# A change to a kernel

A Trainium2 kernel in Tile for eight cores. Each change is traced through the code before it is run; then its result is given, and at the end why.

## The inputs

From the reference program:

~~~python
D_MODEL = 1024
BATCH = 1
SEQ = 512
DEPTH = 2
GRID_W = 64
CTX_LEN = 256
N_MIXERS = 2
N_HEADS = 16
QK_NOPE_DIM = 64
QK_ROPE_DIM = 32
V_HEAD_DIM = 64
Q_LORA_RANK = 512
KV_LORA_RANK = 256
ROPE_THETA = 10000.0
Q_BLOCK = 128
CONV_WIDTH = 31
N_EXPERTS = 64
TOP_K = 6
N_GROUPS = 8
TOPK_GROUPS = 4
EXPERT_DIM = 256
SHARED_DIM = 256
ROUTED_SCALE = 2.5
EXPERT_BLOCK = 128
NORM_EPS = 1e-6
kernel_name = "hybrid_mla_conformer_moe_dit"
_drawn_inputs = setup_float32
def setup_float32(seed: int = 0) -> dict:
    key = jax.random.key(0)
    ks = iter(jax.random.split(key, 40))
    f32 = jnp.float32
    D = D_MODEL
    n_mla = (DEPTH + N_MIXERS - 1) // N_MIXERS
    n_conv = DEPTH // N_MIXERS
    def nrm(shape, scale):
        return jax.random.normal(next(ks), shape, f32) * scale
    def gain(shape):
        return 1.0 + nrm(shape, 0.1)
    return {
        "x": nrm((BATCH, SEQ, D), 1.0),
        "c": nrm((BATCH, D), 1.0),
        "ctx": nrm((BATCH, CTX_LEN, D), 1.0),
        "c_ctx": nrm((D,), 1.0),
        "mod_w": nrm((DEPTH, D, 6 * D), 0.5 * D ** -0.5),
        "mod_b": nrm((DEPTH, 6 * D), 0.02),
        "norm_mix_w": gain((DEPTH, D)),
        "norm_ffn_w": gain((DEPTH, D)),
        "mla_wq_a": nrm((n_mla, D, Q_LORA_RANK), D ** -0.5),
        "mla_q_norm": gain((n_mla, Q_LORA_RANK)),
        "mla_wq_b": nrm((n_mla, Q_LORA_RANK, N_HEADS * (QK_NOPE_DIM + QK_ROPE_DIM)), Q_LORA_RANK ** -0.5),
        "mla_wkv_a": nrm((n_mla, D, KV_LORA_RANK + QK_ROPE_DIM), D ** -0.5),
        "mla_kv_norm": gain((n_mla, KV_LORA_RANK)),
        "mla_wkv_b": nrm((n_mla, KV_LORA_RANK, N_HEADS * (QK_NOPE_DIM + V_HEAD_DIM)), KV_LORA_RANK ** -0.5),
        "mla_wo": nrm((n_mla, N_HEADS * V_HEAD_DIM, D), (N_HEADS * V_HEAD_DIM) ** -0.5),
        "conv_pw1_w": nrm((n_conv, D, 2 * D), D ** -0.5),
        "conv_pw1_b": nrm((n_conv, 2 * D), 0.02),
        "conv_dw_w": nrm((n_conv, CONV_WIDTH, D), CONV_WIDTH ** -0.5),
        "conv_dw_b": nrm((n_conv, D), 0.02),
        "conv_norm_w": gain((n_conv, D)),
        "conv_norm_b": nrm((n_conv, D), 0.02),
        "conv_pw2_w": nrm((n_conv, D, D), D ** -0.5),
        "conv_pw2_b": nrm((n_conv, D), 0.02),
        "router_w": nrm((DEPTH, D, N_EXPERTS), D ** -0.5),
        "router_bias": nrm((DEPTH, N_EXPERTS), 0.01),
        "exp_w1": nrm((DEPTH, N_EXPERTS, D, EXPERT_DIM), D ** -0.5),
        "exp_w3": nrm((DEPTH, N_EXPERTS, D, EXPERT_DIM), D ** -0.5),
        "exp_w2": nrm((DEPTH, N_EXPERTS, EXPERT_DIM, D), EXPERT_DIM ** -0.5),
        "shared_w1": nrm((DEPTH, D, SHARED_DIM), D ** -0.5),
        "shared_w3": nrm((DEPTH, D, SHARED_DIM), D ** -0.5),
        "shared_w2": nrm((DEPTH, SHARED_DIM, D), SHARED_DIM ** -0.5),
        "final_norm_w": gain((D,)),
    }
def setup_float32(seed=0):
    import zlib
    import numpy as np
    out = dict(_drawn_inputs(seed))
    spreads = {}
    factors = {'conv_pw1_b': 4.622, 'conv_dw_b': 3.816, 'conv_norm_b': 4.478, 'conv_pw2_b': 3.299}
    for name, (base, spread) in spreads.items():
        noise = np.random.default_rng([zlib.crc32(name.encode()), seed]).standard_normal(out[name].shape)
        drawn = base * np.exp(spread * noise) if base else spread * noise
        out[name] = __import__('jax').numpy.asarray(drawn.astype(out[name].dtype))
    for name, factor in factors.items():
        out[name] = (out[name] * factor).astype(out[name].dtype)
    return out
def setup_inputs():
    return {k: jnp.asarray(v).astype(jnp.bfloat16) for k, v in setup_float32(0).items()}
~~~

## The kernel

This version passes the check below. Parts that the changes do not touch are left out, as marked.

~~~python
import numpy as np
import ml_dtypes
from concourse import mybir
import concourse.bass as bass
ALL8 = ("core_a", "core_b", "hbm")
BF = mybir.dt.bfloat16
F32 = mybir.dt.float32
I32 = mybir.dt.int32
ACT = mybir.ActivationFunctionType
OP = mybir.AluOpType
AX = mybir.AxisListType
RG = [list(range(8))]
EPS = 1e-6
PT = 22
def input_shard_spec():
    return {
        "x": (None, ALL8, None),
        "ctx": (None, ALL8, None),
        "mod_w": (None, None, ALL8),
        "mod_b": (None, ALL8),
        "mla_wq_b": (None, None, ALL8),
        "mla_wkv_b": (None, None, ALL8),
        "exp_w1": (None, ALL8, None, None),
        "exp_w3": (None, ALL8, None, None),
        "exp_w2": (None, ALL8, None, None),
        "conv_dw_w": (None, None, ALL8),
        "conv_dw_b": (None, ALL8),
    }
def _consts():
    ident = np.eye(128, dtype=np.float32)
    sel = np.zeros((128, 4, 64), np.float32)
    for P in range(128):
# ... lines 33 to 35 left out
    col = np.tile(np.arange(64, dtype=np.float32), 8)
# ... lines 37 to 40 left out
    scale = 96.0 ** -0.5
# ... lines 42 to 48 left out
    iota = np.tile(np.arange(1, 129, dtype=np.float32), (128, 1))
    big = np.concatenate([ident, sel.reshape(128, 256), tri, iota, qtab, qtab2], axis=1)
    return big.astype(ml_dtypes.bfloat16)
def _ktab():
    row = np.repeat(np.arange(8, dtype=np.float32), 64)
    col = np.tile(np.arange(64, dtype=np.float32), 8)
    inv = (10000.0 ** (-np.arange(0, 16, 2, dtype=np.float32) / 16)).astype(np.float32)
    ar, ac = row[:, None] * inv, col[:, None] * inv
    ang = np.concatenate([ar, ar, ac, ac], axis=-1).astype(np.float32)
    sgn = np.where(np.arange(32) % 16 < 8, -1.0, 1.0).astype(np.float32)
    t = np.zeros((8, 96, 64), np.float32)
    t[:, 0:64, 0:32] = np.cos(ang).reshape(8, 64, 32)
    t[:, 0:64, 32:64] = (np.sin(ang) * sgn).reshape(8, 64, 32)
    t[:, 64:96, 0:32] = 1.0
    return t.reshape(768, 64)
def kernel(tc, ins, outs):
    nc = tc.nc
    from contextlib import ExitStack
    with ExitStack() as es:
        _body(tc, nc, ins, outs, es)
def _body(tc, nc, ins, outs, es):
    V, S, G, T, SP = nc.vector, nc.scalar, nc.gpsimd, nc.tensor, nc.sync
    perm = es.enter_context(tc.sbuf_pool(name="perm", bufs=1))
    cur = [perm]
    stack = []
    def phase(name):
        if stack:
            stack.pop().close()
        from contextlib import ExitStack
        e = ExitStack()
        cur[0] = e.enter_context(tc.sbuf_pool(name=name, bufs=1, reuse_waits="tile"))
        stack.append(e)
    wpool = es.enter_context(tc.sbuf_pool(name="wexp", bufs=6))
    pp = es.enter_context(tc.psum_pool(name="ps", bufs=4))
    def sb(shape, dt, name, tag=None, bufs=None, p=None):
        return (p or cur[0]).tile(list(shape), dt, name=name, tag=tag or name, bufs=bufs or 1)
    def big(name):
        return pp.tile([128, 1024], F32, name=name, tag="big", bufs=2)
    def mid(shape, dt, name):
        return pp.tile(list(shape), dt, name=name, tag="mid", bufs=4)
# ... lines 89 to 91 left out
    def after(dma, *ops):
        for op in ops:
            tc.add_manual_dep(dma.ins, op.ins.name,
                              mybir.DependencyInfo(mybir.DependencyClass.Sync, mybir.DependencyReason.DATA),
                              reason="load order")
        return dma
    def rows(ap1d):
        return ap1d.rearrange("(n c) -> n c", c=128)
    def rows2(ap2d):
        return ap2d.rearrange("l (n c) -> (l n) c", c=128)
# ... lines 102 to 117 left out
    modw = []
    for l in range(2):
        t = sb([128, 8, 768], BF, f"modw{l}", tag="modw", p=perm)
        modw.append(t)
    def load_modw(l, *gate):
        src = ins["mod_w"][l].rearrange("(k p) n -> p k n", p=128)
        for k in range(0, 8, 4):
            after(SP.dma_start(out=modw[l][:, k:k + 4, :], in_=src[:, k:k + 4, :]), *gate)
    load_modw(0)
    ident = kc[:, 0:128]
    sel = kc[:, 128:384].rearrange("p (q m) -> p q m", q=4)
    tri = kc[:, 384:512]
    iota1 = kc[:, 512:640]
# ... lines 131 to 136 left out
    wqb = sb([128, 4, 2, 128], BF, "wqb")
# ... lines 138 to 140 left out
    wo = sb([128, 8, 1024], BF, "wo", p=perm)
    def load_att(*gate):
        wqsrc = ins["mla_wq_b"][0].rearrange("(k p) (h n) -> p k h n", p=128, h=2)
        b1 = ins["conv_pw1_b"][0].rearrange("(s n) -> s n", s=2)
        for o, i_ in ((wqa[:], ins["mla_wq_a"][0].rearrange("(k p) n -> p k n", p=128)),
                      (ktl[:], kten[bass.ds(pid * 96, 96), :]),
                      *((wkvb[:, :, s_, h, :], ins["mla_wkv_b"][0].rearrange("(k p) (h s n) -> p k h s n", p=128, h=2, s=2)[:, :, h, s_, :])
                        for s_ in range(2) for h in range(2)),
                      (wqb[:, :, 0, 0:96], wqsrc[:, :, 0, :]),
                      (wqb[:, :, 1, 64:128], wqsrc[:, :, 1, 0:64]),
# ... lines 151 to 161 left out
    for l in range(2):
# ... lines 163 to 167 left out
        shw.append((w1, w3, w2)); rwt.append(rw); rbias.append(rb)
    def load_shared(l, *gate):
        w1, w3, w2 = shw[l]
        for o, i_ in ((w1[:], ins["shared_w1"][l].rearrange("(k p) n -> p k n", p=128)),
                      (w3[:], ins["shared_w3"][l].rearrange("(k p) n -> p k n", p=128)),
                      (w2[:], ins["shared_w2"][l].rearrange("(k p) n -> p k n", p=128))):
            after(SP.dma_start(out=o, in_=i_), *gate)
    def load_expert(l, e, *gate):
        w1 = wpool.tile([128, 8, 256], BF, name=f"ew1_{l}_{e}", tag="ew1")
        w3 = wpool.tile([128, 8, 256], BF, name=f"ew3_{l}_{e}", tag="ew3")
        w2 = wpool.tile([128, 2, 1024], BF, name=f"ew2_{l}_{e}", tag="ew2")
        for t, n in ((w1, "exp_w1"), (w3, "exp_w3"), (w2, "exp_w2")):
            after(SP.dma_start(out=t[:], in_=ins[n][l, e].rearrange("(k p) n -> p k n", p=128)), *gate)
        return w1, w3, w2
    identf = sb([128, 128], F32, "identf", p=perm)
    V.tensor_copy(identf[:], ident)
    negh = sb([128, 1], F32, "negh", p=perm)
    ones_f = sb([128, 1], F32, "ones_f", p=perm)
    G.memset(ones_f[:], 1.0)
    G.memset(negh[:], -0.5)
    ones_c = sb([128, 128], BF, "ones_c", p=perm)
    G.memset(ones_c[:], 1.0 / 1024)
    ones1 = sb([1, 64], BF, "ones1", p=perm)
    G.memset(ones1[:], 1.0)
    def rstd_of(ss, n, D, name):
        t = sb([n, 1], F32, name + "_t", tag="rs_t", bufs=2)
        V.tensor_scalar(t[:], ss, 1.0 / D, EPS, op0=OP.mult, op1=OP.add)
        r = sb([n, 1], F32, name + "_r", tag="rs_r", bufs=2)
        G.tensor_tensor(r[:], t[:], negh[0:n, :], op=OP.pow)
        return r
    def rms_rstd(src, n, D, name):
        junk = sb([n, D], BF, name + "_j", tag="junk")
        ss = sb([n, 1], F32, name + "_s", tag="rs_s", bufs=2)
        S.activation(junk[:], src, ACT.Square, accum_out=ss[:])
        return rstd_of(ss[:], n, D, name)
    def resid(half_ps, g, xprev, name):
        xn = sb([64, 1024], F32, name, tag="xs", bufs=2, p=perm)
        ssq = sb([64, 2], F32, name + "_q", tag="ssq", bufs=2, p=perm)
        junk = sb([64, 1024], BF, name + "_k", tag="junk")
        for n in range(2):
            o, c_ = half_ps(n), slice(n * 512, n * 512 + 512)
            V.tensor_tensor(xn[:, c_], o, g[:, c_], op=OP.mult)
            V.tensor_tensor(xn[:, c_], xn[:, c_], xprev[:, c_], op=OP.add)
            S.activation(junk[:, c_], xn[:, c_], ACT.Square, scale=1.0 / 32.0, accum_out=ssq[:, n:n + 1])
        return xn, ssq
    def rstd_ms(ssq, name):
        t = sb([64, 1], F32, name + "_t", tag="rs_t", bufs=2)
        V.tensor_scalar(t[:], ssq[:, 0:1], ssq[:, 1:2], EPS, op0=OP.add, op1=OP.add)
        r = sb([64, 1], F32, name + "_r", tag="rs_r", bufs=2)
        G.tensor_tensor(r[:], t[:], negh[0:64, :], op=OP.pow)
        return r
# ... lines 219 to 253 left out
    def mv(l, chunk, v=0):
        return mods[l][:, chunk * 8:(chunk + 1) * 8, v]
    def scale_of(l, chunk, wcol, name, v=0):
        t = sb([128, 8], F32, name, tag="sc", bufs=3, p=perm)
        V.scalar_tensor_tensor(t[:], mv(l, chunk, v), 1.0, vT[:, wcol:wcol + 8], op0=OP.add, op1=OP.mult)
        return t
    gates = {}
    def do_gate(l, i, *gate):
        gI = sb([128, 8, 128], BF, f"gI{l}{i}", tag="gI")
        after(G.tensor_tensor(gI[:], ident.unsqueeze(1).to_broadcast([128, 8, 128]),
                              mv(l, (2, 5)[i]).unsqueeze(2).to_broadcast([128, 8, 128]), op=OP.mult), *gate)
        g = sb([64, 1024], BF, f"gate{l}{i}", tag="gate", bufs=3, p=perm)
        for h in range(2):
            ps = mid([64, 512], F32, f"gps{l}{i}{h}")
            T.matmul(ps[:], ones64[:], gI[:, 4 * h:4 * h + 4, :], start=True, stop=True)
            S.activation(g[:, h * 512:(h + 1) * 512], ps[:], ACT.Copy)
        gates[l, i] = g
    def spin(out, rhs, n, *gate):
        m, w = out.shape[0], out.shape[1]
        for i in range(n):
            after(T.matmul(out, ident[:, 0:m], rhs[:, 0:w], start=True, stop=True), *(gate if i == 0 else ()))
# ... lines 275 to 284 left out
    hps = pp.tile([128, 8, 96], BF, name="hps", tag="big", bufs=2)
    for k in range(8):
        T.transpose(hps[:, k, :], xh[:, k * 128:(k + 1) * 128], ident[0:96, 0:96])
    s1x = scale_of(0, 1, 28, "s1x", 0)
    s1c = scale_of(0, 1, 28, "s1c", 1)
# ... lines 290 to 292 left out
    for (a, b, sc_, v) in ((0, 64, s1x, 0), (64, 96, s1c, 1)):
        n = b - a
        V.tensor_tensor(hTf[:, :, a:b], hps[:, :, a:b], sc_[:].unsqueeze(2).to_broadcast([128, 8, n]), op=OP.mult)
        V.tensor_tensor(hT[:, :, a:b], hTf[:, :, a:b], mv(0, 0, v).unsqueeze(2).to_broadcast([128, 8, n]), op=OP.add)
    load_modw(1, got_mod[0])
    for half in (0, 1):
        o, i_ = 8 * half, 8 * (1 - half)
        S.activation(wkva[:, :, 288:320].rearrange("p k (b n) -> p k b n", b=2)[:, :, :, o:o + 8],
                     wkva[:, :, 256:288].rearrange("p k (b n) -> p k b n", b=2)[:, :, :, i_:i_ + 8], ACT.Copy)
        for h, pe in ((0, 64), (1, 0)):
            G.tensor_copy(wqb[:, :, h, pe + 32:pe + 64].rearrange("p k (b n) -> p k b n", b=2)[:, :, :, o:o + 8],
                          wqb[:, :, h, pe:pe + 32].rearrange("p k (b n) -> p k b n", b=2)[:, :, :, i_:i_ + 8])
    kvps = mid([96, 320], F32, "kvps")
    spin(kvps[:], modw[0][:, 0, :], 12, got_mod[0])
    for k in range(8):
        got_kv = T.matmul(kvps[:], hT[:, k, :], wkva[:, k, :], start=(k == 0), stop=(k == 7))
    qps = mid([64, 512], F32, "qps")
    for k in range(8):
        after(T.matmul(qps[:], hT[:, k, 0:64], wqa[:, k, :], start=(k == 0), stop=(k == 7)), *([got_kv] if k == 0 else []))
    rkv = rms_rstd(kvps[:, 0:256], 96, 256, "nkv")
    rq = rms_rstd(qps[:], 64, 512, "nq")
    ckv = sb([96, 384], BF, "ckv")
    V.tensor_scalar(ckv[:, 0:256], kvps[:, 0:256], rkv[:], None, op0=OP.mult)
    kk = sb([96, 64], F32, "kk")
    V.tensor_tensor(kk[:], kvps[:, 256:320], ktl[:], op=OP.mult)
    V.tensor_tensor(ckv[:, 256:384].rearrange("p (d c) -> p d c", d=4), kk[:, 0:32].unsqueeze(1).to_broadcast([96, 4, 32]),
                    kk[:, 32:64].unsqueeze(1).to_broadcast([96, 4, 32]), op=OP.add)
    lat = sb([128, 544], BF, "lat")
    tps = mid([128, 3, 96], BF, "tps")
    for k in range(3):
        T.transpose(tps[:, k, :], ckv[:, k * 128:(k + 1) * 128], ident[0:96, 0:96])
    for k in range(2):
        V.tensor_scalar(lat[:, 256 + 96 * k:352 + 96 * k], tps[:, k, :], vT[:, 48 + k:49 + k], None, op0=OP.mult)
# ... lines 326 to 329 left out
    for k in range(4):
        T.transpose(tq[:, k, :], cq[:, k * 128:(k + 1) * 128], ident[0:64, 0:64])
    got_q = V.tensor_tensor(lat[:, 0:256].rearrange("p (k t) -> p k t", k=4), tq[:],
                    vT[:, 44:48].unsqueeze(2).to_broadcast([128, 4, 64]), op=OP.mult)
    latA = sb([128, 8, 544], BF, "latA")
    with tc.collective(replica_groups=RG, shared_outs=[latA[:]], sems=2) as cc:
        r1, r2 = cc.sems
        cc.remote_dma_broadcast_einops(latA[:, :, 256:544], lat[:, 256:544], remote_sem=r1, repeat="R p f -> S p R f")
        cc.remote_dma_broadcast_einops(latA[:, :, 0:256], lat[:, 0:256], remote_sem=r2, repeat="R p f -> S p R f")
        cc.wait_inc(r1, 16, acquire=[latA[:, :, 256:544]])
        cc.wait_inc(r2, 16, acquire=[latA[:, :, 0:256]])
    def ckvT(k):
        return latA[:, :, 256 + 96 * k:352 + 96 * k]
# ... lines 343 to 347 left out
        after(SP.dma_start(out=rwt[l][:], in_=ins["router_w"][l].rearrange("(k p) n -> p k n", p=128)), got_lat)
        after(SP.dma_start(out=rbias[l][:], in_=ins["router_bias"][l:l + 1, :].to_broadcast([64, 64])), got_lat)
    after(SP.dma_start(out=wo[:], in_=ins["mla_wo"][0].rearrange("(k p) n -> p k n", p=128)), got_lat)
# ... lines 351 to 354 left out
    for half in range(2):
# ... lines 356 to 385 left out
    O = sb([128, 4, 128], BF, "O")
    def scores(h, qi):
        sp = big(f"sp{h}{qi}")
        for half in range(2):
            T.matmul(sp[:, half * 512:half * 512 + 384], qT[h][:, qi * 128:(qi + 1) * 128],
                     kT[h][:, half * 384:(half + 1) * 384], start=True, stop=True)
        spv = sp[:].rearrange("p (a b) -> p a b", a=2)[:, :, 0:384]
        nm = sb([128, 1], F32, f"nm{h}{qi}", tag="nm", bufs=3)
        V.tensor_reduce(nm[:], spv, axis=AX.XY, op=OP.max, negate=True)
        P = sb([128, 768], BF, f"P{h}{qi}", tag="P", bufs=3)
        sm = sb([128, 1], F32, f"sm{h}{qi}", tag="sm", bufs=3)
        S.activation(P[:].rearrange("p (a b) -> p a b", a=2), spv, ACT.Exp, bias=nm[:], accum_out=sm[:])
        return P, sm
# ... lines 399 to 411 left out
    def do_bias(l):
        ps = mid([64, 64], F32, f"bps{l}")
        for k in range(8):
            T.matmul(ps[:], mv(l, 3)[:, k:k + 1].to_broadcast([128, 64]), rwf[l][:, k, :], start=(k == 0), stop=(k == 7))
        t = sb([64, 64], F32, f"bR{l}", p=perm)
        V.tensor_copy(t[:], ps[:])
        u_ = sb([64, 64], F32, f"rb5{l}", p=perm)
        V.tensor_scalar(u_[:], rbias[l][:], 0.5, None, op0=OP.add)
        return t, u_
# ... lines 421 to 442 left out
    for qi in range(4):
        T.transpose(ot[:, qi, :], O[:, qi, :], ident)
    oT = sb([128, 8, 64], BF, "oT")
    got_o = V.tensor_copy(oT[:].rearrange("p s t -> p (s t)"), ot[:].rearrange("p q t -> p (q t)"))
    aT = sb([128, 8, 64], BF, "aT")
    with tc.collective(replica_groups=RG, shared_outs=[aT[:]], sems=1) as cc:
        (r,) = cc.sems
        cc.remote_dma_broadcast_einops(aT[:], oT[:], remote_sem=r, rearrange="R p S f -> S p R f")
        cc.wait_inc(r, 16, acquire=[aT[:]])
    aps = big("aps")
    spin(aps[0:64, 0:512], wo[:, 0, :], 4, got_o)
    def wo_half(n):
        o = aps[0:64, n * 512:(n + 1) * 512]
        for k in range(8):
            T.matmul(o, aT[:, k, :], wo[:, k, n * 512:(n + 1) * 512], start=(k == 0), stop=(k == 7))
        return o
    got_att = V.tensor_copy(sb([1, 1], BF, "aflag")[:], aT[0:1, 0, 0:1])
    ex0 += [load_expert(0, e, got_att) for e in range(2, 5)]
    xq = resid(wo_half, gates[0, 0], xt[0:64, :], "xa0")
    phase("moe0")
    got_hi = [None]
    def norm_T(xs_, ssq, l, sccol_chunk, shchunk, wcol, name, router=None):
        ps = mid([128, 8, 64], F32, name + "_ps")
        for k in range(8):
            T.transpose(ps[:, k, :], xs_[:, k * 128:(k + 1) * 128], identf[0:64, 0:64])
        sc_ = scale_of(l, sccol_chunk, wcol, name + "_sc")
        rs = rstd_ms(ssq, name)
        hsc = sb([128, 8, 64], F32, name + "_hs", tag="hsc")
        V.tensor_tensor(hsc[:], ps[:], sc_[:].unsqueeze(2).to_broadcast([128, 8, 64]), op=OP.mult)
        extra = router(hsc, rs) if router is not None else None
        rp = mid([128, 64], F32, name + "_rp")
        T.matmul(rp[:], rs[:].to_broadcast([64, 128]), identf[0:64, 0:64], start=True, stop=True)
        h32 = sb([128, 8, 64], F32, name + "_h32", tag="h32")
        V.tensor_tensor(h32[:], hsc[:], rp[:].unsqueeze(1).to_broadcast([128, 8, 64]), op=OP.mult)
        hi = sb([128, 8, 64], BF, name + "_hi", tag="hhi", bufs=1)
        got_hi[0] = V.tensor_tensor(hi[:], h32[:], mv(l, shchunk).unsqueeze(2).to_broadcast([128, 8, 64]), op=OP.add)
        return hi, extra
    def moe(l, xq, experts, hook=None):
        xs_, ssq = xq
        bR, rb5 = rbs[l]
        def router(hsc, rs):
            lg = mid([64, 64], F32, f"lg{l}")
            for k in range(8):
                T.matmul(lg[:], hsc[:, k, :], rwf[l][:, k, :], start=(k == 0), stop=(k == 7))
            lx = sb([64, 64], F32, f"lx{l}", tag="lx")
            V.scalar_tensor_tensor(lx[:], lg[:], rs[:], bR[:], op0=OP.mult, op1=OP.add)
            th_ = sb([64, 64], F32, f"tanh{l}", tag="tanh")
            S.activation(th_[:], lx[:], ACT.Tanh, scale=0.5)
            return th_
# ... lines 492 to 523 left out
        wl = sb([128, 4, 8], F32, f"wl{l}", tag="wl")
        with tc.collective(replica_groups=RG, shared_outs=[hA[:], wl[:]], sems=2) as cc:
            r1, r2 = cc.sems
            cc.remote_dma_broadcast_einops(wl[:], wt[:], remote_sem=r2, rearrange="R (p q) (S e) -> S (R p) q e", sizes={"q": 4, "S": 8})
            cc.remote_dma_broadcast_einops(hA[:], ht[:], remote_sem=r1, repeat="R (p q) f -> S (R p) q f", sizes={"q": 4})
            cc.wait_inc(r2, 16, acquire=[wl[:]])
            cc.wait_inc(r1, 16, acquire=[hA[:]])
        w1, w3, w2 = shw[l]
        sha = mid([128, 4, 64], F32, f"sha{l}")
# ... lines 533 to 545 left out
        mb = sb([128, 4, 8], BF, f"mb{l}", tag="mb")
        V.tensor_scalar(mb[:], wl[:], 0.0, None, op0=OP.is_gt)
        psp = mid([128, 4, 8], F32, f"psp{l}")
        T.matmul(psp[:], tri, mb[:], start=True, stop=False)
        for d in (1, 2, 3):
            T.matmul(psp[:, d:4, :], ones_b[:], mb[:, 0:4 - d, :], start=False, stop=(d == 3))
        posm = sb([128, 4, 8], F32, f"posm{l}", tag="posm")
        V.scalar_tensor_tensor(posm[:], psp[:], 1.0, mb[:], op0=OP.add, op1=OP.mult)
        cnp = mid([128, 8], F32, f"cnp{l}")
        for q in range(4):
            T.matmul(cnp[:], ones_b[:], mb[:, q, :], start=(q == 0), stop=(q == 3))
        whl = sb([128, 4, 2, 8], BF, f"whl{l}", tag="whl")
        V.tensor_copy(whl[:, :, 0, :], wl[:])
        V.tensor_tensor(whl[:, :, 1, :], wl[:], whl[:, :, 0, :], op=OP.subtract)
        cnt = sb([128, 8], F32, f"cnt{l}", tag="cnt")
        V.tensor_copy(cnt[:], cnp[:])
        ncl = sb([1, 8], I32, f"ncl{l}", tag="ncl")
        V.tensor_scalar(ncl[:], cnt[0:1, :], 1.0, 128.0, op0=OP.max, op1=OP.min)
        exn = sb([128, 8], F32, f"exn{l}", tag="exn")
        G.tensor_scalar(exn[:], cnt[:], 128.0, 0.0, op0=OP.is_gt, op1=OP.add)
        ex_t = sb([128, 8], F32, f"ext{l}", tag="ext")
        for lim in (256.0, 384.0):
            G.tensor_scalar(ex_t[:], cnt[:], lim, 0.0, op0=OP.is_gt, op1=OP.add)
            G.tensor_tensor(exn[:], exn[:], ex_t[:], op=OP.add)
        inc = sb([128, 8], F32, f"inc{l}", tag="inc")
        G.tensor_copy(inc[:], exn[:])
        for i in range(1, 8):
            G.tensor_tensor(inc[:, i:i + 1], inc[:, i:i + 1], inc[:, i - 1:i], op=OP.add)
        exc = sb([128, 8], F32, f"exc{l}", tag="exc")
        G.tensor_tensor(exc[:], inc[:], exn[:], op=OP.subtract)
        def pick(uc, nm, *gate):
            fe = sb([128, 8], F32, f"fe{nm}", tag="fe", bufs=2)
            fb = sb([128, 8], F32, f"fb{nm}", tag="fb", bufs=2)
            after(V.tensor_scalar(fb[:], exc[:], uc, None, op0=OP.is_le), *gate)
            V.scalar_tensor_tensor(fe[:], inc[:], uc, fb[:], op0=OP.is_gt, op1=OP.mult)
            rr = sb([128, 8], F32, f"rr{nm}", tag="rr", bufs=2)
            off = sb([128, 1], F32, f"off{nm}", tag="off", bufs=2)
            V.tensor_scalar(rr[:], exc[:], uc, -1.0, op0=OP.subtract, op1=OP.add)
            V.scalar_tensor_tensor(rr[:], rr[:], -128.0, fe[:], op0=OP.mult, op1=OP.mult, accum_out=off[:])
            pe = sb([128, 4, 8], F32, f"pe{nm}", tag="pe", bufs=2)
            V.tensor_tensor(pe[:], posm[:], fe[:].unsqueeze(1).to_broadcast([128, 4, 8]), op=OP.mult)
            pu = sb([128, 4], F32, f"pu{nm}", tag="pu", bufs=2)
            V.tensor_reduce(pu[:], pe[:], axis=AX.X, op=OP.add)
            V.tensor_scalar(pu[:], pu[:], off[:], None, op0=OP.subtract)
            ei = sb([128, 1], F32, f"ei{nm}", tag="ei", bufs=2)
            V.scalar_tensor_tensor(rr[:], iota8[:], 1.0, fe[:], op0=OP.mult, op1=OP.mult, accum_out=ei[:])
            eii = sb([1, 1], I32, f"eii{nm}", tag="eii", bufs=2)
            V.tensor_copy(eii[:], ei[0:1, :])
            nu = sb([128, 1], F32, f"nu{nm}", tag="nu", bufs=2)
            V.scalar_tensor_tensor(rr[:], cnt[:], 1.0, fe[:], op0=OP.mult, op1=OP.mult, accum_out=nu[:])
            nui = sb([1, 1], I32, f"nui{nm}", tag="nui", bufs=2)
            V.tensor_scalar(nu[:], nu[:], off[:], None, op0=OP.subtract)
            V.tensor_scalar(nui[:], nu[0:1, :], 1.0, 128.0, op0=OP.max, op1=OP.min)
            return fe, pu, eii, nui
        def load_extra(eii, nm):
            ev = SP.value_load(eii[0:1, 0:1], min_val=0, max_val=7)
            a1 = wpool.tile([128, 8, 256], BF, name=f"xw1{nm}", tag="ew1")
            a3 = wpool.tile([128, 8, 256], BF, name=f"xw3{nm}", tag="ew3")
            a2 = wpool.tile([128, 2, 1024], BF, name=f"xw2{nm}", tag="ew2")
            for t, n in ((a1, "exp_w1"), (a3, "exp_w3"), (a2, "exp_w2")):
                SP.dma_start(out=t[:], in_=ins[n][l, bass.ds(ev, 1)].rearrange("o (k p) n -> p (o k) n", p=128))
            return a1, a3, a2
        def onehot(pcols, nm, bufs=5, gate=()):
            oh = sb([128, 4, 128], BF, f"oh{nm}", tag="oh", bufs=bufs)
            for q in range(4):
                after(V.tensor_scalar(oh[:, q, :], iota1, pcols(q), None, op0=OP.is_equal), *gate)
            return oh
        def slotw(oh, fe, nm):
            wp_ = mid([128, 2, 8], F32, f"wp{nm}")
            for q in range(4):
                T.matmul(wp_[:], oh[:, q, :], whl[:, q], start=(q == 0), stop=(q == 3))
            jk = sb([128, 2, 8], F32, f"jk{nm}", tag="jk", bufs=2)
            ws_ = sb([128, 1], F32, f"wsl{nm}", tag="wsl", bufs=3)
            if isinstance(fe, int):
                V.tensor_tensor(ws_[:], wp_[:, 0, fe:fe + 1], ones_f[:], op=OP.mult)
                V.tensor_tensor(ws_[:], ws_[:], wp_[:, 1, fe:fe + 1], op=OP.add)
            else:
                V.scalar_tensor_tensor(jk[:], wp_[:], 1.0, fe[:].unsqueeze(1).to_broadcast([128, 2, 8]),
                                       op0=OP.mult, op1=OP.mult, accum_out=ws_[:])
            return ws_
        def ohT_of(oh, nm, tag="ohT", bufs=9):
            tp = mid([128, 4, 128], BF, f"tp{nm}")
            for q in range(4):
                T.transpose(tp[:, q, :], oh[:, q, :], ident)
            o = sb([128, 4, 128], BF, f"ohT{nm}", tag=tag, bufs=bufs)
            S.copy(o[:], tp[:])
            return o
        def extent(ap, idx):
            regs = {}
            for key, eng in (("T", T), ("S", S), ("V", V)):
                n = eng.value_load(ap, min_val=1, max_val=128)
                r1, r4, r2 = (eng.shape_register(idx + i) for i in range(3))
                if key == "T":
                    eng.move_shape([r1], [[(1, n)]])
                else:
                    eng.move_shape([r4, r2], [[(1, n), (128, 4)], [(1, n), (128, 2)]])
                regs[key] = (r1, r4, r2)
            return regs
        def gather(oh, rg, nm):
            gp = big(f"gp{nm}")
            gv = gp[:].rearrange("p (k n) -> p k n", k=8)
            r1 = rg["T"][0]
            for k in range(8):
                for q in range(4):
                    T.matmul(gv[:, k, :].shape_from_register(r1), hA[:, q, k * 128:(k + 1) * 128],
                             oh[:, q, :].shape_from_register(r1), start=(q == 0), stop=(q == 3))
            xg = xgt[gather.i % 3]
            gather.i += 1
            g = V.tensor_copy(xg[:, 0:4, :].shape_from_register(rg["V"][1]), gv[:, 0:4, :].shape_from_register(rg["V"][1]))
            S.activation(xg[:, 4:8, :].shape_from_register(rg["S"][1]), gv[:, 4:8, :].shape_from_register(rg["S"][1]), ACT.Copy)
            return xg, g
        gather.i = 0
        def ffn1(xg, w, rg, nm):
            ab = mid([128, 4, 128], F32, f"ab{nm}")
            r1 = rg["T"][0]
            for s_ in range(2):
                for f in range(2):
                    for k in range(8):
                        T.matmul(ab[:, 2 * s_ + f, :].shape_from_register(r1), w[s_][:, k, f * 128:(f + 1) * 128],
                                 xg[:, k, :].shape_from_register(r1), start=(k == 0), stop=(k == 7))
            sa, sb_ = sat[ffn1.i % 2]
            ffn1.i += 1
            S.activation(sa[:].shape_from_register(rg["S"][2]), ab[:, 0:2, :].shape_from_register(rg["S"][2]), ACT.Silu)
            V.tensor_copy(sb_[:].shape_from_register(rg["V"][2]), ab[:, 2:4, :].shape_from_register(rg["V"][2]))
            hid = sb([128, 2, 128], BF, f"hid{nm}", tag="hid", bufs=2)
            ffn1.op = V.tensor_tensor(hid[:], sa[:], sb_[:], op=OP.mult)
            return hid
        ffn1.i = 0
        def ffn2(hid, w, sw, nm, tag="Y", ybufs=9):
            Y = sb([128, 1024], BF, f"Y{nm}", tag=tag, bufs=ybufs)
            for n in range(2):
                yb = mid([128, 512], F32, f"yb{nm}{n}")
                for f in range(2):
                    T.matmul(yb[:], hid[:, f, :], w[2][:, f, n * 512:(n + 1) * 512], start=(f == 0), stop=(f == 1))
                if n == 0:
                    S.activation(Y[:, 0:512], yb[:], ACT.Copy, scale=sw[:])
                else:
                    V.tensor_scalar(Y[:, 512:1024], yb[:], sw[:], None, op0=OP.mult)
            return Y
        uc = sb([128, 1], F32, f"uc{l}", tag="uc")
        G.memset(uc[:], 0.0)
        ohs, rgs, xgs = [], [], []
        nclx = sb([1, 9], I32, f"nclx{l}", tag="nclx")
        def begin(e):
            if e < 2:
                rgs.append(extent(ncl[0:1, e:e + 1], 3 * e))
            g = gather(ohs[e], rgs[e], f"{l}{e}")
            xgs.append(g[0])
            return g[1]
        def counts(e, gate):
            src = ncl[0:1, e:e + 1] if e < 8 else nui[0:1, 0:1]
            after(G.tensor_copy(nclx[0:1, e:e + 1], src), gate)
            rgs.append(extent(nclx[0:1, e:e + 1], 3 * e))
        def next_oh(e, *gate):
            if e < 8:
                ohs.append(onehot(lambda q, e=e: posm[:, q, e:e + 1], f"{l}{e}", gate=gate))
            elif e == 8:
                ohs.append(onehot(lambda q: pu[:, q:q + 1], f"{l}x"))
        next_oh(0)
        sp_ = mid([128, 512], F32, f"spin{l}")
        spin(sp_[:], shw[l][0][:].rearrange("p k n -> p (k n)"), 5, got_w)
        got_x = begin(0)
        next_oh(1)
        begin(1)
        next_oh(2, got_x)
        Ys, oTs = [], []
        exl = list(experts)
        for e in range(9):
            nm = f"{l}{e}"
            if e == 0 and len(exl) == 5:
                exl.append(load_expert(l, 5, got_x))
            if e + 6 < 8:
                exl.append(load_expert(l, e + 6))
            elif e + 6 == 8:
                exl.append(load_extra(eii, f"{l}x"))
            if hook is not None:
                hook(e, got_x)
            if e == 0:
                counts(2, got_x)
            hid = ffn1(xgs[e], exl[e], rgs[e], nm)
            if e == 1:
                fe, pu, eii, nui = pick(uc[:], f"{l}x", got_x)
                nx = sb([1, 1], I32, f"nx{l}", tag="nx")
                V.tensor_copy(nx[:], inc[0:1, 7:8])
            sw = slotw(ohs[e], e if e < 8 else fe, nm)
            oTs.append(ohT_of(ohs[e], nm))
            next_oh(e + 3, got_x)
            if e + 2 < 9:
                begin(e + 2)
            Ys.append(ffn2(hid, exl[e], sw, nm))
            if e + 3 < 9:
                counts(e + 3, ffn1.op)
        yp = sb([128, 8, 768], BF, f"yp{l}", tag="modw", p=perm)[:].rearrange("p a b -> p (a b)")[:, 0:4096] \
            .rearrange("p (q f) -> p q f", q=4)
        G.memset(yp, 0.0)
        nxv = nc.values_load(nx[0:1, 0:1], min_val=0, max_val=24)
        with tc.If(nxv > 1):
            with tc.For_i(1, nxv, 1):
                V.tensor_scalar(uc[:], uc[:], 1.0, None, op0=OP.add)
                fe2, pu2, eii2, nui2 = pick(uc[:], f"{l}o")
                xw2 = load_extra(eii2, f"{l}o")
                oh2 = onehot(lambda q: pu2[:, q:q + 1], f"{l}o")
                rg2 = extent(nui2[0:1, 0:1], 27)
                hid2 = ffn1(gather(oh2, rg2, f"{l}o")[0], xw2, rg2, f"{l}o")
                Y2 = ffn2(hid2, xw2, slotw(oh2, fe2, f"{l}o"), f"{l}o", "Yo", 1)
                oT2 = ohT_of(oh2, f"{l}o", "ohTo", 1)
                for n in range(2):
                    for q in range(4):
                        cb = mid([128, 512], F32, f"cbo{l}{q}{n}")
                        T.matmul(cb[:], oT2[:, q, :], Y2[:, n * 512:(n + 1) * 512], start=True, stop=True)
                        V.tensor_tensor(yp[:, q, n * 512:(n + 1) * 512], yp[:, q, n * 512:(n + 1) * 512], cb[:], op=OP.add)
        ys = big(f"ys{l}")
        yrs = []
        for n in range(2):
            for q in range(4):
                cb = mid([128, 512], F32, f"cb{l}{q}{n}")
                for u in range(9):
                    T.matmul(cb[:], oTs[u][:, q, :], Ys[u][:, n * 512:(n + 1) * 512], start=(u == 0), stop=(u == 8))
                V.tensor_tensor(yp[:, q, n * 512:(n + 1) * 512], yp[:, q, n * 512:(n + 1) * 512], cb[:], op=OP.add)
            if n == 0:
                yr2 = sb([128, 2, 4, 512], BF, f"yr{l}", tag="hA")
            yr = yr2[:, n]
            with tc.collective(replica_groups=RG, shared_outs=[yr], sems=1) as cc:
                (r,) = cc.sems
                cc.remote_dma_broadcast_einops(yr, yp[:, :, n * 512:(n + 1) * 512], remote_sem=r,
                                               rearrange="R (S p) q f -> S (R p) q f", sizes={"S": 8})
                cc.wait_inc(r, 16, acquire=[yr])
            yrs.append(yr)
        def ysum(n):
            o = ys[0:64, n * 512:(n + 1) * 512]
            for f in range(2):
                T.matmul(o, shh[:, f, :], w2[:, f, n * 512:(n + 1) * 512], start=(f == 0), stop=False)
            for q in range(4):
                T.matmul(o, sel[:, q, :], yrs[n][:, q, :], start=False, stop=(q == 3))
            return o
# ... lines 781 to 805 left out
    hi, _ = norm_T(*xq, 1, 1, 0, 36, "cv")
# ... lines 807 to 869 left out
    def pw2_half(n):
        o = ops_[0:64, n * 512:(n + 1) * 512]
        for k in range(8):
            T.matmul(o, sT[:, k, :], pw2[:, k, n * 512:(n + 1) * 512], start=(k == 0), stop=False)
        T.matmul(o, ones1[:], pw2b[:, n * 512:(n + 1) * 512], start=False, stop=True)
        return o
# ... lines 876 to 896 left out
~~~

## The check

Each version is built for the chip and then run in the instruction-level simulator with its race detector on. The run must end, and the outputs must be finite and agree with the reference within bounds. A version can fail by a data race, a semaphore race, a deadlock, NaN or inf, wrong values, a read of memory that it has not written, or a refusal by the build. The simulator fills memory that was never written with NaN and refuses most reads of bytes that still belong to an earlier tile. Tile gives a tile its slot at its first write; tiles of one tag take their slots in the order in which the code first writes them, while other ready work may be reordered; a deadlock over slots is found when the kernel is built.

## Change 1, to the kernel above

~~~diff
--- before.py
+++ after.py
@@ -12,6 +12,8 @@
 RG = [list(range(8))]
 EPS = 1e-6
 PT = 22
+NB = 5
+W = 128 * NB
 def input_shard_spec():
     return {
         "x": (None, ALL8, None),
@@ -189,11 +191,12 @@
     G.memset(ones_c[:], 1.0 / 1024)
     ones1 = sb([1, 64], BF, "ones1", p=perm)
     G.memset(ones1[:], 1.0)
+    rstd_last = [None]
     def rstd_of(ss, n, D, name):
         t = sb([n, 1], F32, name + "_t", tag="rs_t", bufs=2)
         V.tensor_scalar(t[:], ss, 1.0 / D, EPS, op0=OP.mult, op1=OP.add)
         r = sb([n, 1], F32, name + "_r", tag="rs_r", bufs=2)
-        G.tensor_tensor(r[:], t[:], negh[0:n, :], op=OP.pow)
+        rstd_last[0] = G.tensor_tensor(r[:], t[:], negh[0:n, :], op=OP.pow)
         return r
     def rms_rstd(src, n, D, name):
         junk = sb([n, D], BF, name + "_j", tag="junk")
@@ -299,9 +302,6 @@
         o, i_ = 8 * half, 8 * (1 - half)
         S.activation(wkva[:, :, 288:320].rearrange("p k (b n) -> p k b n", b=2)[:, :, :, o:o + 8],
                      wkva[:, :, 256:288].rearrange("p k (b n) -> p k b n", b=2)[:, :, :, i_:i_ + 8], ACT.Copy)
-        for h, pe in ((0, 64), (1, 0)):
-            G.tensor_copy(wqb[:, :, h, pe + 32:pe + 64].rearrange("p k (b n) -> p k b n", b=2)[:, :, :, o:o + 8],
-                          wqb[:, :, h, pe:pe + 32].rearrange("p k (b n) -> p k b n", b=2)[:, :, :, i_:i_ + 8])
     kvps = mid([96, 320], F32, "kvps")
     spin(kvps[:], modw[0][:, 0, :], 12, got_mod[0])
     for k in range(8):
@@ -311,6 +311,12 @@
         after(T.matmul(qps[:], hT[:, k, 0:64], wqa[:, k, :], start=(k == 0), stop=(k == 7)), *([got_kv] if k == 0 else []))
     rkv = rms_rstd(kvps[:, 0:256], 96, 256, "nkv")
     rq = rms_rstd(qps[:], 64, 512, "nq")
+    got_rq = rstd_last[0]
+    for half in (0, 1):
+        o, i_ = 8 * half, 8 * (1 - half)
+        for h, pe in ((0, 64), (1, 0)):
+            after(G.tensor_copy(wqb[:, :, h, pe + 32:pe + 64].rearrange("p k (b n) -> p k b n", b=2)[:, :, :, o:o + 8],
+                                wqb[:, :, h, pe:pe + 32].rearrange("p k (b n) -> p k b n", b=2)[:, :, :, i_:i_ + 8]), got_rq)
     ckv = sb([96, 384], BF, "ckv")
     V.tensor_scalar(ckv[:, 0:256], kvps[:, 0:256], rkv[:], None, op0=OP.mult)
     kk = sb([96, 64], F32, "kk")
@@ -460,6 +466,10 @@
     ex0 += [load_expert(0, e, got_att) for e in range(2, 5)]
     xq = resid(wo_half, gates[0, 0], xt[0:64, :], "xa0")
     phase("moe0")
+    yTP = sb([128, 8, W + 128], BF, "yTP", tag="modw", p=perm)
+    G.memset(yTP[:], 0.0)
+    p1 = sb([128, 1], F32, "p1", p=perm)
+    V.scalar_tensor_tensor(sb([128, 128], BF, "p1j")[:], ident, 1.0, iota1, op0=OP.mult, op1=OP.mult, accum_out=p1[:])
     got_hi = [None]
     def norm_T(xs_, ssq, l, sccol_chunk, shchunk, wcol, name, router=None):
         ps = mid([128, 8, 64], F32, name + "_ps")
@@ -554,17 +564,36 @@
         cnp = mid([128, 8], F32, f"cnp{l}")
         for q in range(4):
             T.matmul(cnp[:], ones_b[:], mb[:, q, :], start=(q == 0), stop=(q == 3))
-        whl = sb([128, 4, 2, 8], BF, f"whl{l}", tag="whl")
-        V.tensor_copy(whl[:, :, 0, :], wl[:])
-        V.tensor_tensor(whl[:, :, 1, :], wl[:], whl[:, :, 0, :], op=OP.subtract)
+        mw = sb([128, 4, 6, 8], BF, f"mw{l}", tag="mw")
+        G.memset(mw[:], 0.0)
+        for q in range(4):
+            G.tensor_copy(mw[:, q, q, :], p1[:].to_broadcast([128, 8]))
+        V.tensor_copy(mw[:, :, 4, :], wl[:])
+        V.tensor_tensor(mw[:, :, 5, :], wl[:], mw[:, :, 4, :], op=OP.subtract)
+        metaP = sb([6, W + 128], F32, f"metaP{l}", tag="metaP")
+        G.memset(metaP[:], 0.0)
         cnt = sb([128, 8], F32, f"cnt{l}", tag="cnt")
         V.tensor_copy(cnt[:], cnp[:])
-        ncl = sb([1, 8], I32, f"ncl{l}", tag="ncl")
-        V.tensor_scalar(ncl[:], cnt[0:1, :], 1.0, 128.0, op0=OP.max, op1=OP.min)
+        ncl = sb([1, 2], I32, f"ncl{l}", tag="ncl")
+        V.tensor_scalar(ncl[:], cnt[0:1, 0:2], 1.0, 128.0, op0=OP.max, op1=OP.min)
+        m1 = sb([128, 8], F32, f"m1{l}", tag="m1")
+        G.tensor_scalar(m1[:], cnt[:], 128.0, 0.0, op0=OP.min, op1=OP.add)
+        om = sb([128, 8], F32, f"om{l}", tag="om")
+        G.tensor_copy(om[:], m1[:])
+        for i in range(1, 8):
+            G.tensor_tensor(om[:, i:i + 1], om[:, i:i + 1], om[:, i - 1:i], op=OP.add)
+        fit = sb([128, 8], F32, f"fit{l}", tag="fit")
+        G.tensor_scalar(fit[:], om[:], float(W), 0.0, op0=OP.is_le, op1=OP.add)
+        ncf = sb([1, 8, 2], F32, f"ncf{l}", tag="ncf")
+        G.tensor_tensor(ncf[:, :, 0], m1[0:1, :], fit[0:1, :], op=OP.mult)
+        G.tensor_tensor(ncf[:, :, 1], om[0:1, :], m1[0:1, :], op=OP.subtract)
+        nco = sb([1, 8, 2], I32, f"nco{l}", tag="nco")
+        G.tensor_scalar(nco[:, :, 0], ncf[:, :, 0], 1.0, 128.0, op0=OP.max, op1=OP.min)
+        G.tensor_scalar(nco[:, :, 1], ncf[:, :, 1], float(W), 0.0, op0=OP.min, op1=OP.add)
         exn = sb([128, 8], F32, f"exn{l}", tag="exn")
-        G.tensor_scalar(exn[:], cnt[:], 128.0, 0.0, op0=OP.is_gt, op1=OP.add)
+        G.tensor_scalar(exn[:], fit[:], -1.0, 1.0, op0=OP.mult, op1=OP.add)
         ex_t = sb([128, 8], F32, f"ext{l}", tag="ext")
-        for lim in (256.0, 384.0):
+        for lim in (128.0, 256.0, 384.0):
             G.tensor_scalar(ex_t[:], cnt[:], lim, 0.0, op0=OP.is_gt, op1=OP.add)
             G.tensor_tensor(exn[:], exn[:], ex_t[:], op=OP.add)
         inc = sb([128, 8], F32, f"inc{l}", tag="inc")
@@ -573,6 +602,8 @@
             G.tensor_tensor(inc[:, i:i + 1], inc[:, i:i + 1], inc[:, i - 1:i], op=OP.add)
         exc = sb([128, 8], F32, f"exc{l}", tag="exc")
         G.tensor_tensor(exc[:], inc[:], exn[:], op=OP.subtract)
+        exf = sb([128, 8], F32, f"exf{l}", tag="exf")
+        G.tensor_tensor(exf[:], exc[:], fit[:], op=OP.subtract)
         def pick(uc, nm, *gate):
             fe = sb([128, 8], F32, f"fe{nm}", tag="fe", bufs=2)
             fb = sb([128, 8], F32, f"fb{nm}", tag="fb", bufs=2)
@@ -580,7 +611,7 @@
             V.scalar_tensor_tensor(fe[:], inc[:], uc, fb[:], op0=OP.is_gt, op1=OP.mult)
             rr = sb([128, 8], F32, f"rr{nm}", tag="rr", bufs=2)
             off = sb([128, 1], F32, f"off{nm}", tag="off", bufs=2)
-            V.tensor_scalar(rr[:], exc[:], uc, -1.0, op0=OP.subtract, op1=OP.add)
+            V.tensor_scalar(rr[:], exf[:], uc, None, op0=OP.subtract)
             V.scalar_tensor_tensor(rr[:], rr[:], -128.0, fe[:], op0=OP.mult, op1=OP.mult, accum_out=off[:])
             pe = sb([128, 4, 8], F32, f"pe{nm}", tag="pe", bufs=2)
             V.tensor_tensor(pe[:], posm[:], fe[:].unsqueeze(1).to_broadcast([128, 4, 8]), op=OP.mult)
@@ -596,7 +627,7 @@
             nui = sb([1, 1], I32, f"nui{nm}", tag="nui", bufs=2)
             V.tensor_scalar(nu[:], nu[:], off[:], None, op0=OP.subtract)
             V.tensor_scalar(nui[:], nu[0:1, :], 1.0, 128.0, op0=OP.max, op1=OP.min)
-            return fe, pu, eii, nui
+            return fe, pu, eii, nui, nu
         def load_extra(eii, nm):
             ev = SP.value_load(eii[0:1, 0:1], min_val=0, max_val=7)
             a1 = wpool.tile([128, 8, 256], BF, name=f"xw1{nm}", tag="ew1")
@@ -613,15 +644,11 @@
         def slotw(oh, fe, nm):
             wp_ = mid([128, 2, 8], F32, f"wp{nm}")
             for q in range(4):
-                T.matmul(wp_[:], oh[:, q, :], whl[:, q], start=(q == 0), stop=(q == 3))
+                T.matmul(wp_[:], oh[:, q, :], mw[:, q, 4:6, :], start=(q == 0), stop=(q == 3))
             jk = sb([128, 2, 8], F32, f"jk{nm}", tag="jk", bufs=2)
             ws_ = sb([128, 1], F32, f"wsl{nm}", tag="wsl", bufs=3)
-            if isinstance(fe, int):
-                V.tensor_tensor(ws_[:], wp_[:, 0, fe:fe + 1], ones_f[:], op=OP.mult)
-                V.tensor_tensor(ws_[:], ws_[:], wp_[:, 1, fe:fe + 1], op=OP.add)
-            else:
-                V.scalar_tensor_tensor(jk[:], wp_[:], 1.0, fe[:].unsqueeze(1).to_broadcast([128, 2, 8]),
-                                       op0=OP.mult, op1=OP.mult, accum_out=ws_[:])
+            V.scalar_tensor_tensor(jk[:], wp_[:], 1.0, fe[:].unsqueeze(1).to_broadcast([128, 2, 8]),
+                                   op0=OP.mult, op1=OP.mult, accum_out=ws_[:])
             return ws_
         def ohT_of(oh, nm, tag="ohT", bufs=9):
             tp = mid([128, 4, 128], BF, f"tp{nm}")
@@ -634,12 +661,12 @@
             regs = {}
             for key, eng in (("T", T), ("S", S), ("V", V)):
                 n = eng.value_load(ap, min_val=1, max_val=128)
-                r1, r4, r2 = (eng.shape_register(idx + i) for i in range(3))
+                ra, r4, r2 = (eng.shape_register(idx + i) for i in range(3))
                 if key == "T":
-                    eng.move_shape([r1], [[(1, n)]])
+                    eng.move_shape([ra], [[(1, n)]])
                 else:
                     eng.move_shape([r4, r2], [[(1, n), (128, 4)], [(1, n), (128, 2)]])
-                regs[key] = (r1, r4, r2)
+                regs[key] = (ra, r4, r2)
             return regs
         def gather(oh, rg, nm):
             gp = big(f"gp{nm}")
@@ -682,10 +709,19 @@
                 else:
                     V.tensor_scalar(Y[:, 512:1024], yb[:], sw[:], None, op0=OP.mult)
             return Y
-        uc = sb([128, 1], F32, f"uc{l}", tag="uc")
-        G.memset(uc[:], 0.0)
-        ohs, rgs, xgs = [], [], []
-        nclx = sb([1, 9], I32, f"nclx{l}", tag="nclx")
+        def ffn2t(hid, w, rg, off, nm):
+            yq = big(f"yq{nm}")
+            yv = yq[:].rearrange("p (c n) -> p c n", c=8)
+            r1 = rg["T"][0]
+            for c in range(8):
+                for f in range(2):
+                    T.matmul(yv[:, c, :], w[2][:, f, c * 128:(c + 1) * 128], hid[:, f, :], start=(f == 0), stop=(f == 1))
+            V.tensor_copy(yTP[:, 0:4, bass.ds(off["V"], 128)], yv[:, 0:4, :])
+            S.activation(yTP[:, 4:8, bass.ds(off["S"], 128)], yv[:, 4:8, :], ACT.Copy)
+        uc0 = sb([128, 1], F32, f"uc0{l}", tag="uc0")
+        G.memset(uc0[:], 0.0)
+        ohs, rgs, xgs, offs = [], [], [], []
+        nclx = sb([1, 18], I32, f"nclx{l}", tag="nclx")
         def begin(e):
             if e < 2:
                 rgs.append(extent(ncl[0:1, e:e + 1], 3 * e))
@@ -693,9 +729,29 @@
             xgs.append(g[0])
             return g[1]
         def counts(e, gate):
-            src = ncl[0:1, e:e + 1] if e < 8 else nui[0:1, 0:1]
-            after(G.tensor_copy(nclx[0:1, e:e + 1], src), gate)
-            rgs.append(extent(nclx[0:1, e:e + 1], 3 * e))
+            src = nco[0:1, e, :] if e < 8 else nui8[0:1, :]
+            after(G.tensor_copy(nclx[0:1, 2 * e:2 * e + 2], src), gate)
+            if e >= 2:
+                rgs.append(extent(nclx[0:1, 2 * e:2 * e + 1], 3 * e))
+            ap = nclx[0:1, 2 * e + 1:2 * e + 2]
+            offs.append({k: eng.value_load(ap, min_val=0, max_val=W) for k, eng in (("S", S), ("V", V))})
+        def meta(e):
+            mt = mid([6, 128], F32, f"mt{l}{e}")
+            for q in range(4):
+                T.matmul(mt[:], mw[:, q, :, e] if e < 8 else mwx[:, q, :], ohs[e][:, q, :], start=(q == 0), stop=(q == 3))
+            S.copy(metaP[:, bass.ds(offs[e]["S"], 128)], mt[:])
+        ohP, wP = [], []
+        def packed_oh(b):
+            pm = mid([128, 6], F32, f"pm{l}{b}")
+            T.transpose(pm[:], metaP[:, b * 128:(b + 1) * 128], identf[0:6, 0:6])
+            pq = sb([128, 6], F32, f"pq{l}{b}", tag="pq", bufs=NB)
+            V.tensor_copy(pq[:], pm[:])
+            w_ = sb([128, 1], F32, f"wP{l}{b}", tag="wP", bufs=NB)
+            V.tensor_tensor(w_[:], pq[:, 4:5], pq[:, 5:6], op=OP.add)
+            o = sb([128, 4, 128], BF, f"ohP{l}{b}", tag="ohP", bufs=NB)
+            for q in range(4):
+                V.tensor_scalar(o[:, q, :], iota1, pq[:, q:q + 1], None, op0=OP.is_equal)
+            ohP.append(o); wP.append(w_)
         def next_oh(e, *gate):
             if e < 8:
                 ohs.append(onehot(lambda q, e=e: posm[:, q, e:e + 1], f"{l}{e}", gate=gate))
@@ -708,7 +764,6 @@
         next_oh(1)
         begin(1)
         next_oh(2, got_x)
-        Ys, oTs = [], []
         exl = list(experts)
         for e in range(9):
             nm = f"{l}{e}"
@@ -721,28 +776,51 @@
             if hook is not None:
                 hook(e, got_x)
             if e == 0:
-                counts(2, got_x)
+                for i in range(3):
+                    counts(i, got_x)
             hid = ffn1(xgs[e], exl[e], rgs[e], nm)
+            if e == 0:
+                meta(0)
+                meta(1)
             if e == 1:
-                fe, pu, eii, nui = pick(uc[:], f"{l}x", got_x)
+                fe, pu, eii, _, nu = pick(uc0[:], f"{l}x", got_x)
+                tot = sb([128, 2], F32, f"tot{l}", tag="tot")
+                G.tensor_scalar(tot[:, 0:1], nu[:], 128.0, om[:, 7:8], op0=OP.min, op1=OP.add)
+                G.tensor_scalar(tot[:, 1:2], tot[:, 0:1], float(W), 0.0, op0=OP.is_le, op1=OP.add)
+                nui8 = sb([1, 2], I32, f"nui8{l}", tag="nui8")
+                n8 = sb([1, 1], F32, f"n8{l}", tag="n8")
+                G.tensor_tensor(n8[:], nu[0:1, :], tot[0:1, 1:2], op=OP.mult)
+                G.tensor_scalar(nui8[:, 0:1], n8[:], 1.0, 128.0, op0=OP.max, op1=OP.min)
+                G.tensor_scalar(nui8[:, 1:2], om[0:1, 7:8], float(W), 0.0, op0=OP.min, op1=OP.add)
+                nxf = sb([1, 1], F32, f"nxf{l}", tag="nxf")
+                G.tensor_tensor(nxf[:], inc[0:1, 7:8], tot[0:1, 1:2], op=OP.subtract)
                 nx = sb([1, 1], I32, f"nx{l}", tag="nx")
-                V.tensor_copy(nx[:], inc[0:1, 7:8])
-            sw = slotw(ohs[e], e if e < 8 else fe, nm)
-            oTs.append(ohT_of(ohs[e], nm))
+                G.tensor_scalar(nx[:], nxf[:], 0.0, 32.0, op0=OP.max, op1=OP.min)
+                uc = sb([128, 1], F32, f"uc{l}", tag="uc")
+                G.tensor_scalar(uc[:], tot[:, 1:2], -1.0, 0.0, op0=OP.add, op1=OP.add)
+                mwt = sb([128, 4, 6, 8], BF, f"mwt{l}", tag="mwt")
+                G.tensor_tensor(mwt[:].rearrange("p q k e -> p (q k) e"), mw[:].rearrange("p q k e -> p (q k) e"),
+                                fe[:].unsqueeze(1).to_broadcast([128, 24, 8]), op=OP.mult)
+                mwf = sb([128, 4, 6], F32, f"mwf{l}", tag="mwf")
+                V.tensor_reduce(mwf[:], mwt[:], axis=AX.X, op=OP.add)
+                mwx = sb([128, 4, 6], BF, f"mwx{l}", tag="mwx")
+                V.tensor_copy(mwx[:], mwf[:])
             next_oh(e + 3, got_x)
             if e + 2 < 9:
                 begin(e + 2)
-            Ys.append(ffn2(hid, exl[e], sw, nm))
+                meta(e + 2)
+            ffn2t(hid, exl[e], rgs[e], offs[e], nm)
             if e + 3 < 9:
                 counts(e + 3, ffn1.op)
-        yp = sb([128, 8, 768], BF, f"yp{l}", tag="modw", p=perm)[:].rearrange("p a b -> p (a b)")[:, 0:4096] \
-            .rearrange("p (q f) -> p q f", q=4)
+            for b in {7: (0, 1, 2), 8: (3, 4)}.get(e, ()):
+                packed_oh(b)
+        yp = sb([128, 4, 1024], BF, f"yp{l}", tag="yp")[:]
         G.memset(yp, 0.0)
-        nxv = nc.values_load(nx[0:1, 0:1], min_val=0, max_val=24)
-        with tc.If(nxv > 1):
-            with tc.For_i(1, nxv, 1):
+        nxv = nc.values_load(nx[0:1, 0:1], min_val=0, max_val=32)
+        with tc.If(nxv > 0):
+            with tc.For_i(0, nxv, 1):
                 V.tensor_scalar(uc[:], uc[:], 1.0, None, op0=OP.add)
-                fe2, pu2, eii2, nui2 = pick(uc[:], f"{l}o")
+                fe2, pu2, eii2, nui2, _ = pick(uc[:], f"{l}o")
                 xw2 = load_extra(eii2, f"{l}o")
                 oh2 = onehot(lambda q: pu2[:, q:q + 1], f"{l}o")
                 rg2 = extent(nui2[0:1, 0:1], 27)
@@ -754,13 +832,22 @@
                         cb = mid([128, 512], F32, f"cbo{l}{q}{n}")
                         T.matmul(cb[:], oT2[:, q, :], Y2[:, n * 512:(n + 1) * 512], start=True, stop=True)
                         V.tensor_tensor(yp[:, q, n * 512:(n + 1) * 512], yp[:, q, n * 512:(n + 1) * 512], cb[:], op=OP.add)
+        Ys = []
+        for b in range(NB):
+            yt = mid([128, 8, 128], BF, f"yt{l}{b}")
+            for c in range(8):
+                T.transpose(yt[:, c, :], yTP[:, c, b * 128:(b + 1) * 128], ident)
+            Y = sb([128, 8, 128], BF, f"Y{l}{b}", tag="Y", bufs=NB)
+            S.activation(Y[:, 0:4, :], yt[:, 0:4, :], ACT.Copy, scale=wP[b][:])
+            V.tensor_scalar(Y[:, 4:8, :], yt[:, 4:8, :], wP[b][:], None, op0=OP.mult)
+            Ys.append(Y[:].rearrange("p c n -> p (c n)"))
         ys = big(f"ys{l}")
         yrs = []
         for n in range(2):
             for q in range(4):
                 cb = mid([128, 512], F32, f"cb{l}{q}{n}")
-                for u in range(9):
-                    T.matmul(cb[:], oTs[u][:, q, :], Ys[u][:, n * 512:(n + 1) * 512], start=(u == 0), stop=(u == 8))
+                for u in range(NB):
+                    T.matmul(cb[:], ohP[u][:, q, :], Ys[u][:, n * 512:(n + 1) * 512], start=(u == 0), stop=(u == NB - 1))
                 V.tensor_tensor(yp[:, q, n * 512:(n + 1) * 512], yp[:, q, n * 512:(n + 1) * 512], cb[:], op=OP.add)
             if n == 0:
                 yr2 = sb([128, 2, 4, 512], BF, f"yr{l}", tag="hA")
~~~

### Trace

1. The hunks in order.
 - `NB = 5`, `W = 640`.
 - `rstd_last` records the G pow; the four `wqb` G copies move after it.
 - `yTP` [128,8,768] BF on perm tag "modw", with a memset; `p1` F32.
 - `whl` becomes `mw` [128,4,6,8]; new `metaP` [6,768] F32, `m1`, `om`, `fit`, `ncf`, `nco`, `exf`; `exn` redefined.
 - `pick` uses `exf` and returns five values; `slotw` reads `mw[:, q, 4:6, :]`; `r1` is renamed `ra`.
 - `ffn2t` uses a "big" PSUM tile and register-offset writes.
 - `counts`, `meta`, `packed_oh` change or appear; `nclx` is [1,18].
 - The e-loop is reworked; `yp` moves to the phase pool; the overflow loop runs from 0.
 - Five packed blocks replace nine `oTs`/`Ys`.

2. `wqb`. The copies move from before `kvps` to after `rq`. Nothing printed between the two places reads `wqb`. `rstd_last[0]` is read immediately after `rms_rstd(qps[:], ...)`, so it names the `nq` pow. That pow depends on `qps`, which needs `wqa` and `hT`, not `wqb`. No cycle; Tile still orders the later `wqb` readers after the copies.

3. The "modw" slot. `sb` gives bufs 1, so modw0, modw1 and `yTP` share one slot of 8*768*2 = 12288 bytes. `yTP` is exactly [128,8,768], so the size is unchanged. Its first write, `G.memset(yTP[:], 0.0)`, now stands at the start of moe0, where `yp` formerly took the slot after the e-loop. Can modw1 still be read later? Its readers are in the left-out `do_mod` and possibly `hook0`. If `hook0` read modw1 late, the `yTP` writes would wait, yq0 and yq1 would hold both "big" slots, gp4 could not start, and a later hook could starve behind ab4. The printed lines do not settle it; it remains a risk. No printed later tile takes the tag.

4. Space. Y goes 9*2048 to 5*2048 (-8192), ohT loses 9*1024 (-9216), whl goes. Added: yp 8192, ohP 5120, metaP 3072, mw and mwt 384 each, p1j 256, and small tiles. The net is about zero in the phase pool; yTP replaces a slot of the same size.

5. `p1` and `mw`. `ident*iota1` summed gives p+1 on partition p, in F32. `G.tensor_copy(mw[:, q, q, :], ...)` puts p+1 in row q of block q; 1..128 are exact in BF. The memset precedes those copies and V's rows 4 and 5. All are SBUF operands, legal for G. The [128,6] stationary view `mw[:, q, :, e]` has partitions in dim 0 and step 8 within the row.

6. Offsets. With counts 50, 40, 60, `om` = 50, 90, 150 and `om - m1` = 0, 50, 90. `nco[:, :, 1]` is clamped to 640, so a 128-wide write ends at 768 or less, inside `yTP` and `metaP`. `value_load(..., max_val=W)` agrees. `cnt` is the same on all partitions because `ones_b` sums it, so row 0 serves.

7. List indices. `begin(0)` and `begin(1)` append rgs 0 and 1. At e=0 `counts(0..2)` append offs 0..2 and only rgs 2. `meta(0)`, `meta(1)`, then `meta(2)` follow. At e=1, counts(4) follows counts(3) from e=0. At e=5, counts(8) reads `nui8`, written at e=1. At e=6, `begin(8)` and `meta(8)` use ohs[8] from e=5 and `mwx` from e=1. `load_extra(eii)` runs at e=2, after `pick`. Every name exists before its first use.

8. Overlapping writes. Expert 0 writes columns 0..127, of which 50..127 are stale `hid` results; expert 1 overwrites from 50. V writes chunks 0:4 in order and S writes 4:8 in order, by Tile's dependencies between the overlapping writes of `yTP`. `metaP` is likewise written by S in ascending order, after G's memset by Tile's dependency. After expert 8, columns past the total have zero metadata, because one-hot columns past a count are zero; index 0 matches no `iota1` value and the weight is 0. Those columns of `yTP` must be finite: they are memset or come from `hid`, whose full width the earlier `ffn2` also multiplied, after which a zero weight had to scale finite values. `sat` initialisation is left out, but a NaN there would already have reached those earlier rows.

9. PSUM. `yq` is 4096 bytes, two banks; groups c=0..3 share a bank. Each group runs f=0,1 to its end before the next `start=True`. The skill says start clears bits, not data, so finished groups survive. V reads bank 0 and S bank 1. `yt` is 8*128*2 = 2048 bytes, one bank; S and V read its halves, and Tile serialises same-bank accesses of two engines within one tile. `mt`, `pm` fit a bank. "big" order is gp0, gp1, gp2, yq0, gp3, yq1: each yq waits only on `hid` and its copies, and no later gp is needed for them, provided `yTP` has its slot.

10. Packed one-hot. `T.transpose(pm, metaP block, identf[0:6, 0:6])` gives [128,6] F32. `iota1 == pq[:, q]` yields slot-by-token, the same orientation as the old `oTs`. Y flattens to c*128+d, matching the `w[2]` columns. All nine metas precede e=7, where blocks 0..2 are built. pq, wP, ohP and Y have five buffers for five live tiles. The extra BF rounding of unweighted y is small.

11. Extra units. For a fitting expert `exf = exc - 1`, so off = 128*(uc-exc+1), as before; for an unfit one off = 128*(uc-exc), which restarts at token 0. With no extras, inc7=0, tot=1, nx=max(-1,0)=0 and the loop is skipped. With inc7=2 and room, uc=0, nx=1, and the loop handles unit 1. Without room, uc=-1 and the loop starts at unit 0. The maximum 8+24=32 matches `max_val=32`. Five values are unpacked at both calls.

12. Does a straddling unfit expert stay harmless? Take om_prev=600, m1=60: om=660, fit=0, count clamps to 1, but `meta` still writes its real indices and weights at columns 600..659. The next offset clamps to 640, so columns 600..639 keep nonzero weights over mostly stale Y, while the loop recomputes the expert. That is wrong data. The same holds for unit 8 if it straddles 640. It needs more than 640 capped slots on one core. The mean is 512*6/64*8 = 384 per core; the router's shared shift spreads it, and 640 would need a strong skew. For these fixed inputs that is possible but unlikely.

13. Moving `yp`. It is a plain tile in the phase pool, memset by G before the loop and the sums; the remote sends read it as they do `oT` and `ht`. `yr` still takes tag "hA" after the last gather.

14. Weighing. No certain fault follows from the printed lines. Two conditional ones remain: late modw1 reads in unseen lines (a deadlock), and a core passing 640 slots (wrong values). The riskiest new access is the register-offset `yTP` write, closed by the clamp `float(W), 0.0, op0=OP.min` against width W+128. The forecast is a pass, with these two reservations.

Verdict before the run: it passes the check (chance of passing: 71 in 100).

### Result

The version passed the check.

## Why change 1 passed

A near version read memory that it had not written, or went out of bounds:

~~~text
concourse.bass_interp.WorkerFailure: Worker process crashed during simulation: 1 (exit code 1), 2 (exit code 1), 3 (exit code 1), 4 (exit code 1), 5 (exit code 1), 6 (exit code 1), 7 (exit code 1), 8 (exit code 1)
Worker 1 raised RuntimeError: Attempt to read data for psum tensor yq00_1445 (id: 60) accessed memory that's potentially conflicting with
- sp12_686 (line 88, id: 35)
- aps_777 (line 88, id: 44)
- gp01_1193 (line 88, 
~~~

From that version to this one:

~~~diff
--- before.py
+++ after.py
@@ -716,6 +716,5 @@
             for c in range(8):
                 for f in range(2):
-                    T.matmul(yv[:, c, :].shape_from_register(r1), w[2][:, f, c * 128:(c + 1) * 128],
-                             hid[:, f, :].shape_from_register(r1), start=(f == 0), stop=(f == 1))
+                    T.matmul(yv[:, c, :], w[2][:, f, c * 128:(c + 1) * 128], hid[:, f, :], start=(f == 0), stop=(f == 1))
             V.tensor_copy(yTP[:, 0:4, bass.ds(off["V"], 128)], yv[:, 0:4, :])
             S.activation(yTP[:, 4:8, bass.ds(off["S"], 128)], yv[:, 4:8, :], ACT.Copy)
~~~

The place that could most easily break is `ffn2t`'s full-width copy out of `yq`: `V.tensor_copy(yTP[:, 0:4, bass.ds(off["V"], 128)], yv[:, 0:4, :])` and its ScalarE twin read all 128 columns of each of the eight chunks, whatever the expert's count. This version writes them all, because `T.matmul(yv[:, c, :], w[2][:, f, c * 128:(c + 1) * 128], hid[:, f, :], ...)` carries no shape register, and `hid` is itself written at full width by `ffn1`.

In the near version the same matmuls used `.shape_from_register(r1)`, so only the first n columns of each chunk were written while the copies stayed 128 wide. Bytes in the remaining columns still belonged to earlier tiles of tag "big". The message names the read of `yq00_1445` and the earlier `sp12_686`, `aps_777` and `gp01`, all of that tag. The reading instruction is not named in the part shown, but the two copies are the only instructions in the printed code that read `yq` out of PSUM.

The deciding rule is the stated check: the simulator refuses most reads of bytes that still belong to an earlier tile, here those of the copies. As long as no unit passes column `W`, the surplus columns then do no harm: the next expert overwrites them, or `metaP` gives them index 0 and weight 0.

On a chip. No chip run of this version is shown, and a pass in the simulator leaves that open.

The trace in hindsight. The forecast was right. Steps 8 and 9 carried it, but only in part: step 8 had the surplus columns come from full-width `hid`, and neither step compared the columns written in `yq` with those copied, the point on which the near version failed.

Step 9 is false in "each yq waits only on `hid` and its copies": its matmuls also read `w[2]`, filled by DMA, and the copies need the offset registers.

The result settles step 3's doubt, resting on the left-out `do_mod` and `hook0`: no deadlock arose over the "modw" slot. Step 8's finite `sat` also rested on left-out lines. Step 12's fault, a unit straddling column 640, still stands in the passing code; these inputs did not expose it beyond the bounds, and whether they reach it is not shown.

To carry over. When a matmul's output width comes from a shape register, compare the columns it writes in that PSUM tile with the columns each later copy reads; a fixed 128-wide copy needs all 128 written in the same tile.
